# A change to a kernel

A Trainium2 kernel in raw Bass. Each change is traced through the code before it is run; then its result is given, and at the end why.

## The inputs

From the reference program:

~~~python
D_MODEL = 1024
BATCH = 1
SEQ = 256
DEPTH = 2
D_CONV = D_MODEL
CONV_GROUPS = 8
SHORT_CONV_K = 3
D_RNN = D_MODEL
RNN_HEADS = 4
RNN_HEAD_DIM = D_RNN // RNN_HEADS
RNN_CONV_K = 4
LRU_C = 8.0
N_BRANCH = 2
D_FF = 2816
D_IN = 3 * D_CONV + 2 * D_RNN + N_BRANCH * D_MODEL
SPLITS = (D_CONV, 2 * D_CONV, 3 * D_CONV, 3 * D_CONV + D_RNN, 3 * D_CONV + 2 * D_RNN)
ALPHA = (2.0 * DEPTH) ** 0.25
BETA = (8.0 * DEPTH) ** -0.25
LN_EPS = 1e-5
DEPTH_2 = 1
CHUNK = 64
QBLK = 128
EPS = 1e-6
REC_HEADS = 4
REC_DK = 128
REC_DV = 128
REC_W = REC_HEADS * REC_DV
ATT_HEADS = 8
ATT_DH = 64
ATT_W = ATT_HEADS * ATT_DH
IDX_HEADS = 8
IDX_DIM = 64
TOPK_MAX = 256
NUM_BUCKETS = 32
MAX_DISTANCE = 128
N_GROUPS = 4
EXPERTS_PER_GROUP = 4
N_EXPERTS = N_GROUPS * EXPERTS_PER_GROUP
TOP_K_EXPERTS = 2
D_EXPERT = 512
MIX_W = REC_W + ATT_W
D_IN_2 = int(sum(IN_SIZES))
IN_OFFSETS = tuple(int(o) for o in np.cumsum(IN_SIZES)[:-1])
_drawn_inputs = setup_inputs
def setup_inputs(seed=0):
    out = dict(first_inputs(seed))
    for name, value in second_inputs(seed + 1).items():
        if name != "x":
            out[name + "_2"] = value
    return out
def setup_inputs(seed=0):
    import zlib
    import numpy as np
    out = dict(_drawn_inputs(seed))
    spreads = {}
    factors = {'b_merge': 2.964,
     'rg_b': 6.037,
     'norm1_g_2': 3.137,
     'norm2_g_2': 8.0,
     'lb_logits_2': 8.0,
     'rec_out_g_2': 8.0,
     'q_norm_g_2': 8.0,
     'k_norm_g_2': 8.0,
     'idx_k_norm_g_2': 3.952,
     'idx_k_norm_b_2': 4.735,
     'attn_out_g_2': 8.0,
     'b_rg_2': 8.0,
     'b_re_2': 42.444}
    for name, (base, spread) in spreads.items():
        noise = np.random.default_rng([zlib.crc32(name.encode()), seed]).standard_normal(out[name].shape)
        drawn = base * np.exp(spread * noise) if base else spread * noise
        out[name] = __import__('jax').numpy.asarray(drawn.astype(out[name].dtype))
    for name, factor in factors.items():
        out[name] = (out[name] * factor).astype(out[name].dtype)
    return out
~~~

## The kernel

This version passes the check below. Parts that the changes do not touch are left out, as marked.

~~~python
from contextlib import ExitStack
import numpy as np
import concourse.bass as bass
from concourse import mybir
F32 = mybir.dt.float32
F32R = mybir.dt.float32r
U8 = mybir.dt.uint8
U32 = mybir.dt.uint32
I32 = mybir.dt.int32
ALU = mybir.AluOpType
ACT = mybir.ActivationFunctionType
AX_X = mybir.AxisListType.X
AX_XY = mybir.AxisListType.XY
P = 128
T = 256
TT = T // P
D = 1024
KD = D // P
DEPTH = 2
D_FF = 2816
FFN_STEPS = D_FF // 256
HEADS = 4
LN_EPS = 1e-5
RMS_EPS = 1e-6
ALPHA = (2.0 * DEPTH) ** 0.25
RING = 3
UNIT = 2048
UNITS_FFN = 3 * FFN_STEPS
UNITS_HALF = 15
UNITS_MERGE = 12
OFF_MIX = UNITS_FFN
OFF_MERGE = OFF_MIX + 2 * UNITS_HALF
OFF_FFN2 = OFF_MERGE + UNITS_MERGE
UNITS_LAYER = OFF_FFN2 + UNITS_FFN
assert UNITS_LAYER % RING == 0 and UNITS_HALF % RING == 0
ROUNDS_LAYER = UNITS_LAYER // RING
# ... lines 37 to 42 left out
LIGHT = 64
# ... lines 44 to 46 left out
SPLITS = 4
# ... lines 48 to 62 left out
BLOCK = [(q, m, width) for q in range(EXPERTS) for _, m, width in BLOCKS_OF[q]]
BLOCKS = len(BLOCK)
# ... lines 65 to 75 left out
EARLIER = [max((b for b in range(n) if BLOCK[b][1] == BLOCK[n][1]), default=None) for n in range(BLOCKS)]
FAR = BLOCKS - 2
# ... lines 78 to 84 stand in the diff
PROJ = {"x_r": 3 * D, "y_r": 4 * D, "c_gate": D, "v": 2 * D, "b_gate": 0, "g_a": 5 * D, "g_b": 6 * D}
# ... lines 86 to 99 left out
A_HEADS = 8
# ... lines 101 to 126 left out
    for before, (g, u, _) in zip(steps, steps[1:]):
# ... lines 128 to 130 left out
    units = []
    def ffn(l, f):
        w1, w2 = a["ffn_w1"][l, f], a["ffn_w2"][l, f]
        return swiglu_units((cols(w1, c), cols(w1, D_FF + c), rows(w2, c)) for c in range(0, D_FF, 256))
# ... lines 135 to 160 left out
def build(nc, t, out):
    ctx = ExitStack()
    with ctx:
# ... lines 164 to 168 left out
        whi = sb("whi", [P, RING, UNIT], F32R)
        wlo = sb("wlo", [P, RING, UNIT], F32R)
        x = sb("x_sb", [P, TT, D])
        xT = sb("xT", [P, KD, 2, T], F32R)
        xThi, xTlo = (xT[:, :, part, :] for part in range(2))
# ... lines 174 to 176 left out
        zero_w = sb("zero_w", [P, P], F32R)
# ... lines 178 to 181 left out
        spare = sb("spare", [P, 1])
        stats = sb("stats", [P, TT, 2, 6])
        mv = sb("mv", [P, TT, 2])
        std = sb("std", [P, TT, 1])
        rstd = sb("rstd", [P, TT, 1])
        var = sb("var", [P, TT, 1])
        newt = sb("newt", [P, 32])
        eps = sb("eps", [P, 2])
# ... lines 190 to 197 left out
        def bank(b, a=0, e=512):
            return ps[:, b * 512 + a:b * 512 + e]
        def banks(b, n):
            return ps[:, b * 512:(b + n) * 512]
        def halves(b, n=1):
# ... lines 203 to 209 stand in the diff
        sil = sb("sil", [P, 2, T], F32, ffn_scope)
        rest = sb("rest", [P, 2, 2, T], F32, ffn_scope)
        hid = sb("hid", [P, 2, 2, T], F32, ffn_scope)
        hhi = sb("hhi", [P, 2, 2, T], F32R, ffn_scope)
        hlo = sb("hlo", [P, 2, 2, T], F32R, ffn_scope)
# ... lines 215 to 293 left out
        before = sort2[:, 0:8, :].rearrange("p a b -> p (a b)")
# ... lines 295 to 302 left out
        slot = sb("slot", [P, TT, 2], F32, route)
# ... lines 304 to 359 left out
        rows_in = sem("rows_in")
        rows_free = sem("rows_free")
# ... lines 362 to 370 left out
        rest_done = sem("rest_done")
        gate_done = sem("gate_done")
        silu_done = sem("silu_done")
        hid_done = sem("hid_done")
        hhi_done = sem("hhi_done")
        hlo_done = sem("hlo_done")
        mv_done = sem("mv_done")
        std_done = sem("std_done")
        x_done = sem("x_done")
        xT_ps = sem("xT_ps")
        xThi_done = sem("xThi_done")
        xTlo_done = sem("xTlo_done")
# ... lines 383 to 402 left out
        mlo_done = sem("mlo_done")
# ... lines 404 to 428 left out
        def row(m, n):
# ... lines 430 to 435 stand in the diff
        def expert_hi_done(p):
# ... lines 437 to 540 left out
        def pe_block2(pe, cols_unit, tokens_unit, rows_unit, high_products, low_products, keep_busy, weights_ready):
# ... lines 542 to 547 left out
            def idle(count):
                for _ in range(count):
# ... lines 550 to 556 stand in the diff
            pe.wait_ge(ev["mod"], 2)
            idle(H1_FILL)
            pe.wait_ge(ev["mod"], 3)
            for i in range(TT):
                for b in range(2):
                    pe.wait_ge(x_done, N_H1 * 4 + (2 * i + b + 1))
                    for k in range(4 * b, 4 * b + 4):
                        last = nc.tensor.transpose(xT_banks(i)[:, k, :], cat[:, i, k * P:(k + 1) * P], eye[:, :])
                    last.then_inc(xT_ps, 1)
                if i == 0:
                    idle(H1_TURN_FILL)
            def first_in_unit():
                outs = [bank(0, 0, T), bank(0, T)]
                pe.wait_ge(xThi_done, 4 * N_H1 + 4)
# ... lines 571 to 776 left out
            def product(q, j):
# ... lines 778 to 780 left out
                for n, m, width in BLOCKS_OF[q]:
                    o = bank((G_BANK if j < 2 else U_BANK)[m])
                    for r in range(4):
# ... lines 784 to 790 left out
                        else:
                            both = light_columns(n, k)
# ... lines 793 to 795 left out
            def first_product():
                pe.wait_ge(*expert_hi_done(0))
                wh, wl = splits[0]
# ... lines 799 to 809 left out
            def turn_hidden(n):
                _, m, width = BLOCK[n]
# ... lines 812 to 820 stand in the diff
                    pe.wait_ge(silu_done, FFN_DONE + n + 1)
                    pe.wait_ge(ev["ucopy"], LIGHT_NO[n] + 1)
                    for a, rows_in_two in enumerate((gated, hide)):
# ... lines 824 to 827 left out
            def outputs(q, j):
                p = expert_unit(q, j)
                unit_split(pe, p)
# ... lines 831 to 837 stand in the diff
                    hi, lo = hT_of[m]
# ... lines 839 to 902 left out
        def act_block2(act, turn, split_xT, silu, hid_hi):
# ... lines 904 to 916 left out
            def root(dst, src, count, n, event):
                act_fn(nrm[:, dst, 0:count], nrm[:, src, 0:count], ACT.Sqrt, bias=eps[:, 1:2],
                       scale=1.0 / n).then_inc(ev[event], 1)
# ... lines 920 to 1052 left out
            def select(c, pair):
# ... lines 1054 to 1056 left out
                act_fn(xsel[:, 0, 2 * pair:2 * pair + 2, c * BATCH:(c + 1) * BATCH], src, ACT.Copy).then_inc(xThi_done, 1)
            def columns(q):
                if q == 1:
                    act.wait_ge(ev["begins"], 1)
                    act.wait_ge(xThi_done, XT_DONE + 4 * BATCHES)
                    act.wait_ge(xTlo_done, XT_DONE + 4 * BATCHES)
                for n, m, width in BLOCKS_OF[q]:
# ... lines 1064 to 1068 left out
                    act_fn(xcur(n), xsel[:, :, :, bass.ds(offset, width)], ACT.Copy).then_inc(ev["xcur"], 1)
            def gate_rows(n):
# ... lines 1071 to 1077 stand in the diff
            def up_rows(n):
                q, m, _ = BLOCK[n]
                act.wait_ge(*expert_used(expert_unit(q, 3) + 1))
# ... lines 1081 to 1087 stand in the diff
                act.wait_ge(ev["hT_ps"], n + 1)
# ... lines 1089 to 1094 left out
                act_fn(hT_of[m][0].rearrange("p f s -> p (f s)"), bank(T_BANK[m]), ACT.Copy).then_inc(hhi_done, 1)
# ... lines 1096 to 1146 left out
        def dve_block2(dve, pieces, turn, split_xT, hid_lo, refine):
# ... lines 1148 to 1639 left out
            def product_rows(n):
                q, m, width = BLOCK[n]
                gated, hide = rows_of[m]
                dve.wait_ge(*expert_used(expert_unit(q, 3) + 1))
# ... lines 1644 to 1650 stand in the diff
                _, m, width = BLOCK[n]
# ... lines 1652 to 1658 stand in the diff
                dve.wait_ge(ev["silT"], LIGHT_NO[n] + 1)
                both, product = light_hidden(m), hide[:, 0:4 * LIGHT]
                v.tensor_tensor(product, gated[:, 0:4 * LIGHT], bank(T_BANK[m], 4 * LIGHT, 8 * LIGHT),
                                ALU.mult).then_inc(hid_done, 1)
# ... lines 1663 to 1667 left out
                v.tensor_copy(both[:, 0], product).then_inc(hhi_done, 1)
                dve.drain()
                v.tensor_tensor(both[:, 1], product, both[:, 0].bitcast(F32), ALU.subtract).then_inc(hlo_done, 1)
# ... lines 1671 to 1791 left out
        def _(pe):
            def weights_ready(rnd, slot):
                pe.wait_ge(lo_done, unit_no(rnd, slot) + 1 + RING)
            def cols_unit(rnd, slot, xh, xl, outs):
                weights_ready(rnd, slot)
                for tile in range(2):
                    for k in range(KD):
                        c = k * 256 + tile * P
                        wh, wl = whi[:, slot, c:c + P], wlo[:, slot, c:c + P]
# ... lines 1801 to 1804 left out
            def wide_product(slot, tile, k, b):
                c = k * 256 + tile * P
                wh, wl = whi[:, slot, c:c + P], wlo[:, slot, c:c + P]
                both = xT[:, k].rearrange("p a t -> p (a t)")
                if k == 0:
                    nc.tensor.matmul(bank(b), wh, both, start=True, stop=False)
                    return nc.tensor.matmul(bank(b, T), wl, xThi[:, k, :], start=False, stop=False)
                nc.tensor.matmul(bank(b, T), wl, xThi[:, k, :], start=False, stop=False)
                return nc.tensor.matmul(bank(b), wh, both, start=False, stop=k == KD - 1)
            def wide_unit(rnd, slot, b):
                weights_ready(rnd, slot)
                for tile in range(2):
# ... lines 1817 to 1834 stand in the diff
                    c = k * 256 + tile * P
                    nc.tensor.matmul(out, whi[:, slot, c:c + P], xThi[:, k, :], start=start and k == 0, stop=False)
                    nc.tensor.matmul(out, wlo[:, slot, c:c + P], xThi[:, k, :], start=False, stop=False)
# ... lines 1838 to 1842 left out
            def first_half_unit(rnd, slot, outs):
# ... lines 1844 to 1846 left out
                    last = low_products(slot, tile, range(KD), outs[tile], True)
# ... lines 1848 to 1857 stand in the diff
                high_products(slot, 1, range(4), outs[1], False)
# ... lines 1859 to 1872 stand in the diff
                    o = bank(b, i * T, (i + 1) * T)
                    for k in range(KD):
                        wh, wl = whi[:, slot, k * 256:(k + 1) * 256], wlo[:, slot, k * 256:(k + 1) * 256]
# ... lines 1876 to 1880 left out
            def rows_unit(rnd, slot, hh, hl, start, stop):
                weights_ready(rnd, slot)
                for i in range(TT):
                    for k in range(2):
# ... lines 1885 to 1890 left out
                        for n in range(2):
                            c = k * D + n * 512
                            last = nc.tensor.matmul(bank(4 + 2 * i + n), lo, whi[:, slot, c:c + 512],
                                                    start=False, stop=stop and k == 1)
# ... lines 1895 to 1907 stand in the diff
                        nc.tensor.matmul(bank(4 + bank_no), h, whi[:, slot, c:c + 512], start=False, stop=False)
                        nc.tensor.matmul(bank(4 + bank_no), h, wlo[:, slot, c:c + 512], start=False, stop=False)
                        ins = nc.tensor.matmul(bank(4 + bank_no), lo, whi[:, slot, c:c + 512], start=False,
                                               stop=j == 1 and k == 1)
# ... lines 1912 to 1925 stand in the diff
                pe.wait_ge(x_done, n * 4 + (j + 1))
                for k in range(4 * b, 4 * b + 4):
                    last = nc.tensor.transpose(stream_banks(i)[:, k, :], x[:, i, k * P:(k + 1) * P], eye[:, :])
                last.then_inc(xT_ps, 1)
            def open_sums():
# ... lines 1931 to 1937 stand in the diff
                else:
                    first_unit(*at(base, 0), n)
                wide_unit(*at(base, 1), 2)
                if f == 0:
                    pe.wait_ge(setup_dve, 2)
                open_sums()
# ... lines 1944 to 1953 stand in the diff
                    for s in range(2):
                        down_proj(base + 2 * i, 4 + 3 * s, s, f * FFN_STEPS + 2 * i + s + 1)
                        gate_up(base + 2 * i, 5 + 3 * s, f * FFN_STEPS + 2 * i + s + 2)
# ... lines 1957 to 1963 stand in the diff
                                     stop=True)
            def very_first_unit():
                for half in range(2):
                    pe.wait_ge(xTlo_done, 2 * half + 2)
# ... lines 1968 to 1983 left out
            for j in range(4):
                turn_piece(0, j)
# ... lines 1986 to 1993 stand in the diff
                    for u, unit in enumerate(HALF):
# ... lines 1995 to 2009 left out
                        for gt in range(2):
                            for a in range(2):
                                for jt in range(2):
                                    o = halves(4, 4)[:, gt * 4 + a * 2 + jt, :]
                                    for k in range(2):
                                        c = ((gt * 2 + a) * 2 + k) * 256 + jt * P
                                        wh, wl = whi[:, slot, c:c + P], wlo[:, slot, c:c + P]
# ... lines 2017 to 2021 left out
                for i, (kind, q) in enumerate(MERGE):
# ... lines 2023 to 2030 left out
                    elif q < 2:
                        pe.wait_ge(mlo_done, l * 4 + q + 1)
# ... lines 2033 to 2043 stand in the diff
            act_fn = nc.scalar.activation
            def split(rnd, slot, first=False):
# ... lines 2046 to 2048 left out
                act_fn(whi[:, slot, :], raw[:, slot, :], ACT.Copy).then_inc(hi_done, 1)
            def turn(base, o):
                split(*at(base, o + RING))
            def split_xT(n):
                for i in range(TT):
                    for b in range(2):
# ... lines 2055 to 2079 stand in the diff
                act_fn(lbt[:, 3:5, :], lbt[:, 1:3, :], ACT.Exp).then_inc(setup_act, 1)
                act_fn(csil[:, :], cvec[:, 0, :], ACT.Tanh, scale=0.5).then_inc(setup_act, 1)
            def ffn(base, f):
                rest_of(0, base, 0)
                turn(base, 0)
# ... lines 2085 to 2104 stand in the diff
            for slot in range(1, RING):
                split(0, slot, first=True)
# ... lines 2107 to 2114 stand in the diff
                    g = l * 2 + hf
                    act.wait_ge(half_start, g + 1)
                    act.wait_ge(yblo_done, g + 1)
                    for u, (name, a) in enumerate(HALF):
# ... lines 2119 to 2139 left out
                        if name == "x_r":
# ... lines 2141 to 2143 left out
                            for jt in range(2):
                                c = 2 * a + jt
                                ins = act_fn(xc[:, c, :], xrp[:, jt, 0:T], ACT.Identity,
                                             bias=now[:, V_RCB, c:c + 1], scale=now[:, V_RC, c:c + 1])
# ... lines 2148 to 2152 left out
                        elif name == "c_gate":
                            act.wait_ge(cv_part, hd + 1)
                            act_fn(zpad[:, :, 2:], src, ACT.Copy).then_inc(free, 1)
                        elif name == "v" and a == 1:
                            act.wait_ge(yb_done, g + 1)
                            act_fn(ybhi[:, bass.ds(hf * 4, 4), :], gel[:, :, :], ACT.Copy).then_inc(ybhi_done, 1)
                        elif name == "b_gate":
                            act.wait_ge(cv_done, hd + 1)
                            act_fn(yahi[:, kt, :], cv[:, :, :], ACT.Copy).then_inc(yahi_done, 1)
                        elif name in ("g_a", "g_b"):
                            dst, vec = (ga, V_BM) if name == "g_a" else (gb, V_BM + 1)
                            for jt in range(2):
                                c = 2 * a + jt
                                ins = act_fn(dst[:, bass.ds(hf * 4 + c, 1), :].rearrange("p o t -> p (o t)"),
                                             src[:, jt, :], ACT.Tanh, bias=now[:, vec, c:c + 1], scale=0.5)
# ... lines 2168 to 2186 stand in the diff
            v = nc.vector
            def refine(r, root, var, t):
# ... lines 2189 to 2198 left out
            def split(rnd, slot):
                dve.wait_ge(hi_done, unit_no(rnd, slot) + 1)
                v.tensor_tensor(wlo[:, slot, :], raw[:, slot, :], whi[:, slot, :].bitcast(F32),
                                ALU.subtract).then_inc(lo_done, 1)
            def turn(base, o):
                split(*at(base, o + RING))
            def split_xT(n):
                for i in range(TT):
                    for b in range(2):
                        dve.wait_ge(xThi_done, n * 4 + (2 * i + b + 1))
                        ks, sl = slice(4 * b, 4 * b + 4), slice(i * P, (i + 1) * P)
                        v.tensor_tensor(xTlo[:, ks, sl], xT_banks(i)[:, ks, :], xThi[:, ks, sl].bitcast(F32),
                                        ALU.subtract).then_inc(xTlo_done, 1)
            def stream_lo(n, j):
                i, b = PIECES[j]
                dve.wait_ge(xThi_done, n * 4 + (j + 1))
# ... lines 2215 to 2221 stand in the diff
                dve.drain()
                dve.wait_ge(silu_done, count)
                v.scalar_tensor_tensor(hid[:, par], sil[:, :, :], 0.5, hid[:, par], ALU.mult, ALU.mult).then_inc(hid_done, 1)
            def gate_sum(count):
# ... lines 2226 to 2233 stand in the diff
            def norm(n, units, then):
                def summed(i, h):
                    cs = slice(512 * h, 512 * h + 512)
                    if (i, h) == (1, 1):
                        dve.wait_ge(used, units)
# ... lines 2239 to 2243 left out
                def moments(i):
                    dve.drain()
                    return v.bn_aggr(mv[:, i, :], stats[:, i, :, :].rearrange("p a b -> p (a b)"))
                def centred(i, h):
                    cs = slice(512 * h, 512 * h + 512)
                    return v.scalar_tensor_tensor(x[:, i, cs], x[:, i, cs], mv[:, i, 0:1], lnrow[:, 0, cs], ALU.subtract, ALU.mult)
# ... lines 2250 to 2299 stand in the diff
                v.memset(tick[:, :], 0.0).then_inc(rows_free, 1)
            def ada_piece(l, piece, parity, before):
                dve.drain()
                dve.wait_ge(ada_in[parity], l * (16 * ADA_PIECES // 2) + before * 16 + 16)
                part = mod[:, bass.ds(piece * 512, 512)]
# ... lines 2305 to 2308 left out
                v.memset(tick[:, :], 0.0).then_inc(ada_used, 1)
# ... lines 2310 to 2320 stand in the diff
                    gate_sum(f * FFN_STEPS + 2 * i + s + 2)
# ... lines 2322 to 2339 stand in the diff
                if piece is not None:
                    ada_piece(l, piece, piece % 2, piece // 2)
# ... lines 2342 to 2576 left out
~~~

## The check

Each version is built for the chip and then run in the instruction-level simulator with its race detector on. The run must end, and the outputs must be finite and agree with the reference within bounds. A version can fail by a data race, a semaphore race, a deadlock, NaN or inf, wrong values, a read of memory that it has not written, or a refusal by the build. The simulator fills memory that was never written with NaN and refuses most reads of bytes that still belong to an earlier tile. The race detector takes semaphore waits and drains, with what follows from them, as order. Queue order serves between TensorE's matmuls and transposes, except in the row-tile case below; on another engine it does not order a compute instruction's write after an earlier compute instruction's read, whatever the distance. It also counts as data races, when nothing orders them, two engines on one PSUM bank and 32-partition quadrant, reads included; two matmuls from different row tiles of one tiling mode into one bank and quadrant; and two Pool instructions in which different Q7 cores both read or both write the same 16 partitions, the cores being counted from each operand's start partition. A wait on an engine's compute instruction covers its earlier compute instructions. Most reads of SBUF or PSUM bytes last written under another tensor's name are refused, padding included.

## Change 1, to the kernel above

~~~diff
--- before.py
+++ after.py
@@ -78,7 +78,7 @@
 FAR_SLOT = ROW_OF[FAR]
 FAR_BANKS = [5, 6, 7, 0]
 GATHER_BANKS = [(5, 6, 7), (2, 3, 4)]
-NORM_FILL, MERGE_FILL, H1_FILL, H1_TURN_FILL, H2_FILL, TURN_FILL = 20, 18, 25, 8, 17, 5
+MIX_FILL, TILE_FILL, H1_FILL, H1_TURN_FILL, H2_FILL, TURN_FILL = 10, 4, 25, 8, 17, 5
 PICK_FILL, PLACE_FILL, FIRST_FILL = 20, 16, 8
 COLD_FILL, START_FILL = 14, 12
 V_SC, V_RC, V_RCB, V_BM, V_RGB, V_A, NVEC = 0, 3, 7, 8, 10, 12, 13
@@ -203,7 +203,7 @@
             return banks(b, n).rearrange("p (c t) -> p c t", t=T)
         def stream_banks(i):
             return banks(4 + 2 * i, 2).rearrange("p (k t) -> p k t", t=P)
-        PIECES = [(0, 0), (1, 0), (0, 1), (1, 1)]
+        PIECES = [(0, 0), (0, 1), (1, 0), (1, 1)]
         def xT_banks(i):
             return banks(2 * i, 2).rearrange("p (k t) -> p k t", t=P)
         ffn_scope = ExitStack()
@@ -430,6 +430,7 @@
             return m[:, n * D:(n + 1) * D]
         AV_BANK = [6, 0]
         FFN_DONE = DEPTH * 2 * FFN_STEPS
+        HID_DONE = DEPTH * 2 * (FFN_STEPS + 1)
         XT_DONE = 4 * (N_H2 + 1)
         def expert_used(n):
             return used, UNITS + n
@@ -550,7 +551,7 @@
                     mm(bank(4), zero_w[:, :], zero_w[:, :].unsqueeze(1).to_broadcast([P, 4, P]), start=True, stop=True)
             pe.wait_ge(ada_used, ADA_PIECES * DEPTH)
             mod_sums(0, 0)
-            pe.wait_ge(mv_done, 3 * DEPTH)
+            pe.wait_ge(mv_done, 3 * DEPTH * TT)
             mod_sums(1, 4)
             pe.wait_ge(ev["mod"], 1)
             mod_sums(2, 0)
@@ -812,9 +813,9 @@
                 o = bank(T_BANK[m])
                 gated, hide = rows_of[m]
                 if EARLIER[n] is not None:
-                    pe.wait_ge(hlo_done, FFN_DONE + EARLIER[n] + 1)
+                    pe.wait_ge(hlo_done, HID_DONE + EARLIER[n] + 1)
                 if width == SLOTS:
-                    pe.wait_ge(hid_done, FFN_DONE + n + 1)
+                    pe.wait_ge(hid_done, HID_DONE + n + 1)
                     for f in range(4):
                         last = nc.tensor.transpose(o[:, f * P:(f + 1) * P], hide[:, f * P:(f + 1) * P], eye[:, :])
                 else:
@@ -831,7 +832,7 @@
                 wh, wl = splits[p % SPLITS]
                 for n, m, width in BLOCKS_OF[q]:
                     if j == 4:
-                        pe.wait_ge(hlo_done, FFN_DONE + n + 1)
+                        pe.wait_ge(hlo_done, HID_DONE + n + 1)
                         if m == 0 and n >= 1:
                             pe.wait_ge(ev["y_left"], n)
                             pe.wait_ge(ev["y_right"], n)
@@ -1071,7 +1072,7 @@
                 q, m, width = BLOCK[n]
                 act.wait_ge(*expert_used(expert_unit(q, 1) + 1))
                 if EARLIER[n] is not None:
-                    act.wait_ge(hid_done, FFN_DONE + EARLIER[n] + 1)
+                    act.wait_ge(hid_done, HID_DONE + EARLIER[n] + 1)
                 elif m == 0:
                     act.wait_ge(ev["oneh0"], 2)
                 act_fn(rows_of[m][0], bank(G_BANK[m]), ACT.Silu if width == SLOTS else ACT.Copy).then_inc(silu_done, 1)
@@ -1081,7 +1082,7 @@
                 if EARLIER[n] is not None:
                     act.wait_ge(ev["hT_ps"], EARLIER[n] + 1)
                     if BLOCK[EARLIER[n]][2] == LIGHT:
-                        act.wait_ge(hlo_done, FFN_DONE + EARLIER[n] + 1)
+                        act.wait_ge(hlo_done, HID_DONE + EARLIER[n] + 1)
                 act_fn(rows_of[m][1], bank(U_BANK[m]), ACT.Copy).then_inc(ev["ucopy"], 1)
             def turned_hidden(n):
                 _, m, width = BLOCK[n]
@@ -1644,7 +1645,7 @@
                 if EARLIER[n] is not None:
                     dve.wait_ge(ev["hT_ps"], EARLIER[n] + 1)
                     if BLOCK[EARLIER[n]][2] == LIGHT:
-                        dve.wait_ge(hlo_done, FFN_DONE + EARLIER[n] + 1)
+                        dve.wait_ge(hlo_done, HID_DONE + EARLIER[n] + 1)
                 dve.wait_ge(silu_done, FFN_DONE + n + 1)
                 v.tensor_tensor(hide, gated, bank(U_BANK[m]), ALU.mult).then_inc(hid_done, 1)
             def turned_hidden(n):
@@ -1652,7 +1653,7 @@
                 hi, lo = hT_of[m]
                 gated, hide = rows_of[m]
                 if width == SLOTS:
-                    dve.wait_ge(hhi_done, FFN_DONE + n + 1)
+                    dve.wait_ge(hhi_done, HID_DONE + n + 1)
                     v.tensor_tensor(lo.rearrange("p f s -> p (f s)"), bank(T_BANK[m]),
                                     hi.rearrange("p f s -> p (f s)").bitcast(F32), ALU.subtract).then_inc(hlo_done, 1)
                     return
@@ -1817,18 +1818,30 @@
                     for k in range(KD):
                         last = wide_product(slot, tile, k, b + tile)
                 last.then_inc(used, 1)
+            def tile_product(slot, tile, k, b, i):
+                c = k * 256 + tile * P
+                wh, wl = whi[:, slot, c:c + P], wlo[:, slot, c:c + P]
+                sl = slice(i * P, (i + 1) * P)
+                both = bank(b).rearrange("p (a t) -> p a t", t=T)[:, :, sl]
+                low = bank(b, T + i * P, T + (i + 1) * P)
+                if k == 0:
+                    nc.tensor.matmul(both, wh, xT[:, k, :, sl], start=True, stop=False)
+                    return nc.tensor.matmul(low, wl, xThi[:, k, sl], start=False, stop=False)
+                nc.tensor.matmul(low, wl, xThi[:, k, sl], start=False, stop=False)
+                return nc.tensor.matmul(both, wh, xT[:, k, :, sl], start=False, stop=k == KD - 1)
             def first_unit(rnd, slot, n):
-                for j in range(3):
-                    turn_piece(n, j)
-                for half in range(2):
-                    pe.wait_ge(xTlo_done, n * 4 + (2 * half + 2))
-                    if half == 0:
-                        weights_ready(rnd, slot)
-                    for tile in range(2):
-                        for k in range(4 * half, 4 * half + 4):
-                            last = wide_product(slot, tile, k, tile)
-                        if (half, tile) == (0, 0):
-                            turn_piece(n, 3)
+                turn_piece(n, 1)
+                weights_ready(rnd, slot)
+                for i in range(TT):
+                    if i == 1:
+                        keep_busy(TILE_FILL)
+                        turn_piece(n, 2)
+                        turn_piece(n, 3)
+                    for half in range(2):
+                        pe.wait_ge(xTlo_done, n * 4 + (2 * i + half + 1))
+                        for tile in range(2):
+                            for k in range(4 * half, 4 * half + 4):
+                                last = tile_product(slot, tile, k, tile, i)
                 last.then_inc(used, 1)
             def high_products(slot, tile, ks, out, start):
                 for k in ks:
@@ -1848,10 +1861,11 @@
                 last.then_inc(used, 1)
             def first_turned_unit(rnd, slot, b, n):
                 outs = [bank(b, 0, T), bank(b, T)]
-                nc.tensor.matmul(bank(b), zero_w[:, :], xT[:, 0].rearrange("p a t -> p (a t)"), start=True, stop=False)
-                for j in range(3):
-                    turn_piece(n, j)
-                pe.wait_ge(xThi_done, n * 4 + 2)
+                nc.tensor.matmul(bank(b), zero_w[:, :], zero_w[:, :].unsqueeze(1).to_broadcast([P, 4, P]), start=True, stop=False)
+                turn_piece(n, 1)
+                keep_busy(MIX_FILL)
+                turn_piece(n, 2)
+                pe.wait_ge(xThi_done, n * 4 + 3)
                 weights_ready(rnd, slot)
                 high_products(slot, 0, range(4), outs[0], False)
                 turn_piece(n, 3)
@@ -1859,14 +1873,15 @@
                 pe.wait_ge(xThi_done, n * 4 + 4)
                 for tile in range(2):
                     high_products(slot, tile, range(4, KD), outs[tile], False)
-                pe.wait_ge(xTlo_done, n * 4 + 2)
+                pe.wait_ge(xTlo_done, n * 4 + 3)
                 low_products(slot, 0, range(4), outs[0], False)
                 pe.wait_ge(xTlo_done, n * 4 + 4)
                 low_products(slot, 0, range(4, KD), outs[0], False)
                 low_products(slot, 1, range(KD), outs[1], True).then_inc(used, 1)
             def keep_busy(count):
                 for _ in range(count):
-                    nc.tensor.matmul(bank(3), zero_w[:, :], xT[:, 0].rearrange("p a t -> p (a t)"), start=True, stop=True)
+                    nc.tensor.matmul(bank(3), zero_w[:, :], zero_w[:, :].unsqueeze(1).to_broadcast([P, 4, P]), start=True,
+                                     stop=True)
             def tokens_unit(rnd, slot, xh, xl, b):
                 weights_ready(rnd, slot)
                 for i in range(TT):
@@ -1895,13 +1910,13 @@
                     if stop and i == 0:
                         last.then_inc(y0_done, 1)
                 last.then_inc(used, 1)
-            def last_rows(units, parts, before, third_first):
+            def last_rows(units, parts, before, n):
                 def part(j, bank_no):
                     (rnd, slot), (hh, hl) = units[j], parts[j]
                     i, n = bank_no // 2, bank_no % 2
-                    if bank_no == 0:
+                    if bank_no % 2 == 0:
                         weights_ready(rnd, slot)
-                        pe.wait_ge(*before[j])
+                        pe.wait_ge(*before[j][i])
                     for k in range(2):
                         h, lo = hh[:, k, i * P:(i + 1) * P], hl[:, k, i * P:(i + 1) * P]
                         c = k * D + n * 512
@@ -1912,14 +1927,13 @@
                     return ins
                 part(0, 0)
                 part(0, 1)
-                if third_first:
-                    part(0, 2)
                 part(1, 0).then_inc(y0_done, 1)
                 part(1, 1).then_inc(y0_done, 1)
-                if not third_first:
-                    part(0, 2)
+                part(0, 2)
                 part(1, 2).then_inc(y0_done, 1)
                 part(0, 3).then_inc(used, 1)
+                if n is not None:
+                    turn_piece(n, 0)
                 part(1, 3).then_inc(used, 1)
             def turn_piece(n, j):
                 i, b = PIECES[j]
@@ -1931,7 +1945,7 @@
                 for b in range(4, 8):
                     nc.tensor.matmul(bank(b), zero_w[:, :], xT[:, 0].rearrange("p a t -> p (a t)"),
                                      start=True, stop=False)
-            def ffn(base, f, n):
+            def ffn(base, f, n, after):
                 if f == 0:
                     very_first_unit()
                     turn_constants()
@@ -1944,10 +1958,10 @@
                 def gate_up(rnd, o, count):
                     pe.wait_ge(gate_done, count)
                     wide_unit(*at(rnd, o), 0)
-                    pe.wait_ge(hid_done, count)
+                    pe.wait_ge(hid_done, count + f)
                     wide_unit(*at(rnd, o + 1), 2)
                 def down_proj(rnd, o, par, count):
-                    pe.wait_ge(hlo_done, count)
+                    pe.wait_ge(hlo_done, count + f)
                     rows_unit(*at(rnd, o), hhi[:, par], hlo[:, par], False, False)
                 gate_up(base, 2, f * FFN_STEPS + 1)
                 with pe.Fori(0, FFN_STEPS // 2 - 1) as i:
@@ -1957,7 +1971,9 @@
                 down_proj(base, UNITS_FFN - 5, 0, (f + 1) * FFN_STEPS - 2)
                 gate_up(base, UNITS_FFN - 4, (f + 1) * FFN_STEPS - 1)
                 last_rows([at(base, UNITS_FFN - 2), at(base, UNITS_FFN - 1)], [(hhi[:, 1], hlo[:, 1]), (hhi[:, 0], hlo[:, 0])],
-                          [(hlo_done, (f + 1) * FFN_STEPS - 1), (hlo_done, (f + 1) * FFN_STEPS)], True)
+                          [[(hlo_done, f * (FFN_STEPS + 1) + FFN_STEPS - 1)] * TT,
+                           [(hlo_done, (f + 1) * (FFN_STEPS + 1) - TT + i + 1) for i in range(TT)]],
+                          after)
             def warm_up(count):
                 for _ in range(count):
                     nc.tensor.matmul(bank(3), zero_w[:, :], zero_w[:, :].unsqueeze(1).to_broadcast([P, 4, P]), start=True,
@@ -1986,8 +2002,7 @@
             warm_up(START_FILL)
             for l in range(DEPTH):
                 lay = l * ROUNDS_LAYER
-                ffn(lay, l * 2, l * 3)
-                keep_busy(NORM_FILL)
+                ffn(lay, l * 2, l * 3, l * 3 + 1)
                 for hf in range(2):
                     base = lay + OFF_MIX // RING + hf * (UNITS_HALF // RING)
                     g = l * 2 + hf
@@ -2033,11 +2048,8 @@
                         rows_unit(*at(base, i), xThi[:, 2 * q:2 * q + 2], xTlo[:, 2 * q:2 * q + 2], q == 0, False)
                 last_rows([at(base, UNITS_MERGE - 2), at(base, UNITS_MERGE - 1)],
                           [(xThi[:, 2 * q:2 * q + 2], xTlo[:, 2 * q:2 * q + 2]) for q in (2, 3)],
-                          [(mlo_done, l * 4 + 3), (mlo_done, l * 4 + 4)], False)
-                keep_busy(MERGE_FILL)
-                ffn(lay + OFF_FFN2 // RING, l * 2 + 1, l * 3 + 2)
-                if l < DEPTH - 1:
-                    keep_busy(NORM_FILL)
+                          [[(mlo_done, l * 4 + 3)] * TT, [(mlo_done, l * 4 + 4)] * TT], l * 3 + 2)
+                ffn(lay + OFF_FFN2 // RING, l * 2 + 1, l * 3 + 2, l * 3 + 3 if l < DEPTH - 1 else None)
             pe_block2(pe, cols_unit, tokens_unit, rows_unit, high_products, low_products, keep_busy, weights_ready)
         @block.scalar
         def _(act):
@@ -2055,25 +2067,36 @@
                         act.wait_ge(xT_ps, n * 4 + (2 * i + b + 1))
                         ks = slice(4 * b, 4 * b + 4)
                         act_fn(xThi[:, ks, i * P:(i + 1) * P], xT_banks(i)[:, ks, :], ACT.Copy).then_inc(xThi_done, 1)
-            def split_stream(n):
-                for j, (i, b) in enumerate(PIECES):
-                    act.wait_ge(xT_ps, n * 4 + (j + 1))
-                    ks = slice(4 * b, 4 * b + 4)
-                    act_fn(xThi[:, ks, i * P:(i + 1) * P], stream_banks(i)[:, ks, :], ACT.Copy).then_inc(xThi_done, 1)
+            def split_piece(n, j):
+                i, b = PIECES[j]
+                act.wait_ge(xT_ps, n * 4 + (j + 1))
+                ks = slice(4 * b, 4 * b + 4)
+                act_fn(xThi[:, ks, i * P:(i + 1) * P], stream_banks(i)[:, ks, :], ACT.Copy).then_inc(xThi_done, 1)
+            def split_stream(n, base, o):
+                norm_root(n - 1, 0)
+                split_piece(n, 0)
+                split_piece(n, 1)
+                turn(base, o)
+                norm_root(n - 1, 1)
+                split_piece(n, 2)
+                split_piece(n, 3)
             def rest_of(u, base, o):
                 act.wait_ge(used, unit_no(*at(base, o)) + 1)
                 src = banks(2 * u, 2).rearrange("p (c part t) -> p c part t", part=2, t=T)[:, :, 1, :]
                 act_fn(rest[:, u], src, ACT.Copy).then_inc(rest_done, 1)
+            def hid_hi_tile(par, count, f, i):
+                act.wait_ge(hid_done, count + f + i)
+                sl = slice(i * P, (i + 1) * P)
+                act_fn(hhi[:, par, :, sl], hid[:, par, :, sl], ACT.Copy).then_inc(hhi_done, 1)
             def silu(count):
                 act.wait_ge(gate_done, count)
                 act_fn(sil[:, :, :], sil[:, :, :], ACT.Silu).then_inc(silu_done, 1)
-            def hid_hi(par, count):
-                act.wait_ge(hid_done, count)
+            def hid_hi(par, count, f):
+                act.wait_ge(hid_done, count + f)
                 act_fn(hhi[:, par], hid[:, par], ACT.Copy).then_inc(hhi_done, 1)
-            def norm(n):
-                act_fn(spare[:, :], eps[:, 0:1], ACT.Sqrt)
-                act.wait_ge(mv_done, n + 1)
-                act_fn(std[:, :, 0], mv[:, :, 1], ACT.Sqrt, bias=eps[:, 0:1]).then_inc(std_done, 1)
+            def norm_root(n, i):
+                act.wait_ge(mv_done, n * TT + i + 1)
+                act_fn(std[:, i, :], mv[:, i, 1:2], ACT.Sqrt, bias=eps[:, 0:1]).then_inc(std_done, 1)
             def setup_functions():
                 act.wait_ge(setup_dve, 3)
                 act_fn(spt[:, 1, :], spt[:, 0, :], ACT.Exp, scale=-1.0).then_inc(setup_act, 1)
@@ -2085,20 +2108,33 @@
                 silu(f * FFN_STEPS + 1)
                 rest_of(1, base, 1)
                 turn(base, 1)
-                hid_hi(0, f * FFN_STEPS + 1)
+                hid_hi(0, f * FFN_STEPS + 1, f)
                 if f == 0:
                     setup_functions()
-                with act.Fori(0, FFN_STEPS // 2) as i:
+                def step(i, s):
+                    o, par = 2 + 3 * s, 1 - s
+                    rest_of(0, base + 2 * i, o)
+                    turn(base + 2 * i, o)
+                    silu(f * FFN_STEPS + 2 * i + s + 2)
+                    rest_of(1, base + 2 * i, o + 1)
+                    turn(base + 2 * i, o + 1)
+                    hid_hi(par, f * FFN_STEPS + 2 * i + s + 2, f)
+                    turn(base + 2 * i, o + 2)
+                with act.Fori(0, FFN_STEPS // 2 - 1) as i:
                     for s in range(2):
-                        o, par = 2 + 3 * s, 1 - s
-                        rest_of(0, base + 2 * i, o)
-                        turn(base + 2 * i, o)
-                        silu(f * FFN_STEPS + 2 * i + s + 2)
-                        rest_of(1, base + 2 * i, o + 1)
-                        turn(base + 2 * i, o + 1)
-                        hid_hi(par, f * FFN_STEPS + 2 * i + s + 2)
-                        turn(base + 2 * i, o + 2)
-            split_stream(0)
+                        step(i, s)
+                step(FFN_STEPS // 2 - 1, 0)
+                count = (f + 1) * FFN_STEPS
+                rest_of(0, base, UNITS_FFN - 4)
+                turn(base, UNITS_FFN - 4)
+                silu(count)
+                rest_of(1, base, UNITS_FFN - 3)
+                for i in range(TT):
+                    hid_hi_tile(0, count, f, i)
+                act_fn(spare[:, :], eps[:, 0:1], ACT.Sqrt)
+                turn(base, UNITS_FFN - 3)
+            for j in range(4):
+                split_piece(0, j)
             act.wait_ge(loaded[0], 16)
             act_fn(whi[:, 0, 0:D], raw[:, 0, 0:D], ACT.Copy).then_inc(first_hi, 1)
             act_fn(whi[:, 0, D:], raw[:, 0, D:], ACT.Copy).then_inc(hi_done, 1)
@@ -2107,8 +2143,7 @@
             for l in range(DEPTH):
                 lay = l * ROUNDS_LAYER
                 ffn(lay, l * 2)
-                norm(l * 3)
-                split_stream(l * 3 + 1)
+                split_stream(l * 3 + 1, lay, UNITS_FFN - 2)
                 turn(lay, UNITS_FFN - 1)
                 with act.Fori(0, 2) as hf:
                     base = lay + OFF_MIX // RING + hf * (UNITS_HALF // RING)
@@ -2168,19 +2203,22 @@
                             ins.then_inc(free, 1)
                 base = lay + OFF_MERGE // RING
                 for i, (kind, q) in enumerate(MERGE):
-                    if i < UNITS_MERGE - 1:
+                    if i < UNITS_MERGE - 2:
                         turn(base, i)
                     if kind == "rnn":
                         act.wait_ge(m_done, l * 4 + q + 1)
                         act_fn(xThi[:, 2 * q:2 * q + 2, :], ga[:, 2 * q:2 * q + 2, :], ACT.Copy, scale=0.5).then_inc(mhi_done, 1)
-                norm(l * 3 + 1)
-                split_stream(l * 3 + 2)
+                act_fn(spare[:, :], eps[:, 0:1], ACT.Sqrt)
+                split_stream(l * 3 + 2, base, UNITS_MERGE - 2)
                 turn(base, UNITS_MERGE - 1)
                 ffn(lay + OFF_FFN2 // RING, l * 2 + 1)
-                norm(l * 3 + 2)
                 if l < DEPTH - 1:
-                    split_stream(l * 3 + 3)
+                    split_stream(l * 3 + 3, lay + OFF_FFN2 // RING, UNITS_FFN - 2)
                     turn(lay + OFF_FFN2 // RING, UNITS_FFN - 1)
+                else:
+                    norm_root(l * 3 + 2, 0)
+                    turn(lay + OFF_FFN2 // RING, UNITS_FFN - 2)
+                    norm_root(l * 3 + 2, 1)
             act_block2(act, turn, split_xT, silu, hid_hi)
         @block.vector
         def _(dve):
@@ -2215,7 +2253,7 @@
                 ks, sl = slice(4 * b, 4 * b + 4), slice(i * P, (i + 1) * P)
                 v.tensor_tensor(xTlo[:, ks, sl], stream_banks(i)[:, ks, :], xThi[:, ks, sl].bitcast(F32),
                                 ALU.subtract).then_inc(xTlo_done, 1)
-            def hidden(par, count):
+            def hidden(par, count, f):
                 dve.wait_ge(rest_done, 2 * count)
                 high = banks(2, 2).rearrange("p (c part t) -> p c part t", part=2, t=T)[:, :, 0, :]
                 v.tensor_tensor(hid[:, par], high, rest[:, 1], ALU.add)
@@ -2226,8 +2264,8 @@
                 dve.wait_ge(rest_done, 2 * count - 1)
                 high = banks(0, 2).rearrange("p (c part t) -> p c part t", part=2, t=T)[:, :, 0, :]
                 v.tensor_tensor(sil[:, :, :], high, rest[:, 0], ALU.add).then_inc(gate_done, 1)
-            def hid_lo(par, count):
-                dve.wait_ge(hhi_done, count)
+            def hid_lo(par, count, f):
+                dve.wait_ge(hhi_done, count + f)
                 v.tensor_tensor(hlo[:, par], hid[:, par], hhi[:, par].bitcast(F32), ALU.subtract).then_inc(hlo_done, 1)
             def pieces(i):
                 return [slice(0, D)] if i == 0 else [slice(0, 512), slice(512, D)]
@@ -2250,50 +2288,46 @@
                 def scaled(i, h):
                     cs = slice(512 * h, 512 * h + 512)
                     return v.scalar_tensor_tensor(x[:, i, cs], x[:, i, cs], rstd[:, i, 0:1], lnrow[:, 1, cs], ALU.mult, ALU.add)
+                def root(i):
+                    dve.wait_ge(std_done, n * TT + i + 1)
+                    v.reciprocal(rstd[:, i, :], std[:, i, :])
+                    dve.drain()
+                    v.tensor_scalar(newt[:, i:i + 1], rstd[:, i, :], rstd[:, i, 0:1], var[:, i, 0:1], ALU.mult, ALU.mult)
+                    dve.drain()
+                    v.scalar_tensor_tensor(rstd[:, i, :], newt[:, i:i + 1], 1.5, rstd[:, i, :], ALU.add, ALU.mult)
+                    dve.drain()
+                def normed(i):
+                    moments(i).then_inc(mv_done, 1)
+                    dve.drain()
+                    v.tensor_scalar(var[:, i, :], mv[:, i, 1:2], LN_EPS, -0.5, ALU.add, ALU.mult)
+                    if i == 0:
+                        dve.wait_ge(rows_in, n * 32 + 32)
+                    centred(i, 0)
+                    last = centred(i, 1)
+                    if (then, i) == ("block2", 1):
+                        last.then_inc(rows_free, 1)
+                    root(i)
+                    for h in range(2):
+                        ins = scaled(i, h)
+                        if then != "block2":
+                            ins.then_inc(x_done, 1)
                 summed(0, 0)
                 summed(0, 1)
-                moments(0)
-                dve.drain()
-                dve.wait_ge(rows_in, n * 32 + 32)
-                centred(0, 0)
-                centred(0, 1)
+                normed(0)
                 summed(1, 0)
+                if then == "ffn":
+                    stream_lo(n + 1, 0)
                 summed(1, 1)
-                moments(1).then_inc(mv_done, 1)
-                dve.drain()
-                v.tensor_scalar(var[:, :, 0], mv[:, :, 1], LN_EPS, -0.5, ALU.add, ALU.mult)
-                centred(1, 0)
-                dve.drain()
-                dve.wait_ge(std_done, n + 1)
-                v.reciprocal(rstd[:, :, 0], std[:, :, 0])
-                dve.drain()
-                for i in range(TT):
-                    v.tensor_scalar(newt[:, i:i + 1], rstd[:, i, :], rstd[:, i, 0:1], var[:, i, 0:1], ALU.mult, ALU.mult)
-                dve.drain()
-                v.scalar_tensor_tensor(rstd[:, :, 0], newt[:, 0:TT], 1.5, rstd[:, :, 0], ALU.add, ALU.mult)
-                dve.drain()
+                if then == "ffn":
+                    stream_lo(n + 1, 1)
+                normed(1)
                 if then == "block2":
-                    scaled(0, 0)
-                    scaled(0, 1)
-                    centred(1, 1).then_inc(rows_free, 1)
-                    dve.drain()
-                    scaled(1, 0)
-                    scaled(1, 1)
+                    dve.drain()
                     for i in range(TT):
                         for h in range(2):
                             v.bn_stats(stats[:, i, h, :], x[:, i, 512 * h:512 * h + 512])
                         dve.drain()
                     return
-                def piece(j):
-                    scaled(*PIECES[j]).then_inc(x_done, 1)
-                for j in range(3):
-                    piece(j)
-                if then == "ffn":
-                    stream_lo(n + 1, 0)
-                    stream_lo(n + 1, 1)
-                centred(1, 1)
-                dve.drain()
-                piece(3)
                 for j in range(2 if then == "ffn" else 0, 4):
                     stream_lo(n + 1, j)
                 dve.drain()
@@ -2310,11 +2344,40 @@
             def ffn(base, f, peeled=0, beside=None):
                 gate_sum(f * FFN_STEPS + 1)
                 turn(base, 0)
-                hidden(0, f * FFN_STEPS + 1)
-                hid_lo(0, f * FFN_STEPS + 1)
+                hidden(0, f * FFN_STEPS + 1, f)
+                hid_lo(0, f * FFN_STEPS + 1, f)
                 if peeled:
                     beside(0, False)
                     beside(0, True)
+                def last_step(alone):
+                    count = (f + 1) * FFN_STEPS
+                    turn(base, UNITS_FFN - 5)
+                    gate_sum(count)
+                    turn(base, UNITS_FFN - 4)
+                    if not alone:
+                        beside(FFN_STEPS - 1, False)
+                    high = banks(2, 2).rearrange("p (c part t) -> p c part t", part=2, t=T)[:, :, 0, :]
+                    def tile_hidden(i):
+                        sl = slice(i * P, (i + 1) * P)
+                        if i == 0:
+                            dve.wait_ge(rest_done, 2 * count)
+                            dve.wait_ge(silu_done, count)
+                        v.tensor_tensor(hid[:, 0, :, sl], high[:, :, sl], rest[:, 1, :, sl], ALU.add)
+                        dve.drain()
+                        v.scalar_tensor_tensor(hid[:, 0, :, sl], sil[:, :, sl], 0.5, hid[:, 0, :, sl], ALU.mult,
+                                               ALU.mult).then_inc(hid_done, 1)
+                    def tile_lo(i):
+                        sl = slice(i * P, (i + 1) * P)
+                        dve.wait_ge(hhi_done, count + f + i)
+                        v.tensor_tensor(hlo[:, 0, :, sl], hid[:, 0, :, sl], hhi[:, 0, :, sl].bitcast(F32),
+                                        ALU.subtract).then_inc(hlo_done, 1)
+                    tile_hidden(0)
+                    tile_hidden(1)
+                    tile_lo(0)
+                    tile_lo(1)
+                    if not alone:
+                        beside(FFN_STEPS - 1, True)
+                    turn(base, UNITS_FFN - 3)
                 def step(i, s, alone):
                     o, par = 2 + 3 * s, 1 - s
                     turn(base + 2 * i, o - 1)
@@ -2322,18 +2385,23 @@
                     turn(base + 2 * i, o)
                     if not alone:
                         beside(2 * i + s + 1, False)
-                    hidden(par, f * FFN_STEPS + 2 * i + s + 2)
-                    hid_lo(par, f * FFN_STEPS + 2 * i + s + 2)
+                    hidden(par, f * FFN_STEPS + 2 * i + s + 2, f)
+                    hid_lo(par, f * FFN_STEPS + 2 * i + s + 2, f)
                     if not alone:
                         beside(2 * i + s + 1, True)
                     turn(base + 2 * i, o + 1)
                 for i in range(peeled):
                     for s in range(2):
-                        step(i, s, False)
+                        if (i, s) == (FFN_STEPS // 2 - 1, 1):
+                            last_step(False)
+                        else:
+                            step(i, s, False)
                 if peeled < FFN_STEPS // 2:
-                    with dve.Fori(peeled, FFN_STEPS // 2) as i:
+                    with dve.Fori(peeled, FFN_STEPS // 2 - 1) as i:
                         for s in range(2):
                             step(i, s, True)
+                    step(FFN_STEPS // 2 - 1, 0, True)
+                    last_step(True)
             def ada_pieces(l, step, late):
                 first, second = ADA_STEPS[step]
                 piece = second if late else first
~~~

### Trace

1. The hunks in order:
   - Two fill constants are replaced by `MIX_FILL` and `TILE_FILL`, with new values. `PIECES` becomes (0,0),(0,1),(1,0),(1,1). `HID_DONE` = 4·12 = 48 is added.
   - The PE wait on `mv_done` becomes 3·DEPTH·TT = 12.
   - The expert-block waits on `hid_done`, `hhi_done` and `hlo_done` take base `HID_DONE`.
   - PE: new `tile_product`, and `first_unit` goes token tile by token tile (banks 0, 1, fill in bank 3). `first_turned_unit` is reordered. `keep_busy` reads only `zero_w`.
   - `last_rows` gets per-tile waits and puts `turn_piece(n, 0)` (bank 4) before `part(1, 3)` (bank 7). `ffn` waits gain `+ f`.
   - ACT: `split_piece`, `split_stream` and `norm_root` per tile, `hid_hi_tile`, the last FFN step peeled, and the turn of the last-but-one unit moved behind piece 1.
   - DVE: norm per tile (`mv`, `var`, `std`, `rstd`, `newt`), and `last_step` with two `hid` and two `hlo` halves.

2. Semaphore totals. FFN_STEPS = 11. Each FFN gives 10 whole-step increments plus two tile increments, so 12 on each of `hid_done`, `hhi_done`, `hlo_done`.
   - Step 1 of FFN f waits `f*11+1+f` = 12f+1, which is right.
   - The last `gate_up` waits (f+1)·11−1+f = 12f+10, step 10.
   - `hid_hi_tile` waits 12f+11 and 12f+12.
   - `last_rows` waits 12f+10 for part 0, then `(f+1)*12 - TT + i + 1` = 12f+11 and 12f+12.
   - After four FFNs the total is 48 = `HID_DONE`.
   - `silu_done` still moves 11 times per FFN, so the retained `silu_done, FFN_DONE + n + 1` is right.

3. Does peeling lose a unit? ACT's trip i=4, s=0 turns offsets 26, 27, 28 (28 = UNITS_FFN−5). The tail turns 29 and 30. `split_stream` turns 31 and the caller 32. DVE `last_step` turns 28, 29, 30, as the old trip did. `par` for s=1 is 0, matching `hid[:, 0]` and `hhi[:, 0]`. In the last layer's else branch 31 is turned between the roots. None is lost.

4. Tile halves on DVE. `tile_hidden` adds, drains, multiplies, and increments. `tile_lo(i)` waits for ACT's `hhi_done`, and ACT waited for `hid_done`.
   - The overwrite of `hid[:, 0]` follows step 9's `hid_lo`; step 10's `hidden` has a drain between.
   - ACT's overwrite of `hhi[:, 0]` follows PE's `down_proj(base, UNITS_FFN - 5, 0, ...)`, because `rest_of(1, base, UNITS_FFN - 3)` waits `used` of a later PE unit. Closed.

5. Norm with tile 0 first. `moments(0)` drains, writes `mv[0]` and increments `mv_done` to 2n+1. ACT waits `n * TT + i + 1` and writes `std[0]`. DVE waits `std_done` 2n+1. Every same-engine read after write (`mv` to `var`, `rstd` to `newt`, `newt` to `rstd`, `rstd` to `scaled`) has a drain; `var` and `x` are covered by the drain after `reciprocal`. `norm_root` rewrites `std[i]` only after a later `mv_done`, which follows drains behind the old `reciprocal`. `x_done` rises in the order (0,0),(0,1),(1,0),(1,1), the new `PIECES`. For "block2", the early `rows_free` still leaves only `scaled(1, *)` reads of `lnrow[:, 1]` behind it, as in the old order.

6. Is there a cycle around `turn_piece(n, 0)` inside `last_rows`? PE needs `x_done` 4n+1. DVE needs `y0_done` 1 and 2, given by `part(1, 0)` and `part(1, 1)` earlier, and ACT's `norm_root(n-1, 0)`. ACT reaches that after `turn(..., UNITS_FFN - 3)`, whose slot PE has already left. DVE's `stream_lo(n + 1, 0)` needs `split_piece(n, 0)`, which needs this same transpose. `summed(1, 1)` needs `part(1, 3)`, which PE runs next. No cycle in the printed lines.

7. Does DVE wait for the moved turn before the norm? Outside the last layer's else branch, ACT now splits the unit behind UNITS_FFN−2 or UNITS_MERGE−2 only after `split_piece(n, 1)`, which needs `x_done`. If DVE called that turn ahead of `norm`, it would hang. The DVE main sequence is left out. Printed DVE `ffn` ends at UNITS_FFN−3, so no printed line puts the turn ahead. PE needs only the unit behind UNITS−3 for `weights_ready` in `first_unit`; for FFN boundaries that is turned before the norm.

8. PSUM traffic. `turn_piece(n, 0)` writes bank 4 after `summed(0, 0)` read it, ordered by `x_done`. Piece 1 writes bank 5 likewise; pieces 2 and 3 write banks 6 and 7 after `x_done` 4n+3, behind `summed(1, 1)`. ACT reads bank 4 while PE accumulates in bank 7: different banks. `open_sums` rewrites 4 to 7 only after `xTlo_done` 4n+4. Bank 3 fills follow the last `hlo_done` wait in an FFN; after the merge the old code filled bank 3 at nearly the same point.

9. `has_written` in `tile_product`. For i=1, k=0 `start=True` clears the whole bank's bits. The Trainium skill, PSUM page, states that bits, not data, are cleared. Tile 0's sums finished all eight k earlier, so nothing more adds to columns 0:128 or 256:384. The `low` product at k=0 follows `both`, whose write set the bits of its columns, so it adds. The moving operand is [P, 2, 128] and the output two runs of 128 in one bank: legal. Waits 4n+1..4n+4 match (tile, half). In `first_turned_unit`, k 0..3 over both tiles needs pieces 0 and 2, and the waits are 4n+3.

10. Overwriting merge operands. The last merge part reads `xThi[:, 6:8, P:2P]` after `turn_piece(n, 0)` is issued. Piece 0 writes k 0..3, tokens 0:128: disjoint. Its earlier readers, the q=0 and q=1 units, precede the transpose on PE, and `xT_ps` covers them. Piece 1 writes k 4..7 only after a transpose behind `part(1, 3)`. `keep_busy` no longer reads `xT`, so the fill cannot race with the splits.

11. `very_first_unit` keeps `pe.wait_ge(xTlo_done, 2 * half + 2)`. With the new order, value 2 covers only token tile 0. If the hidden body multiplies k 0..3 for all 256 tokens, does piece 2 race? On ACT, `first_hi` now follows `for j in range(4): split_piece(0, j)`, as it followed `split_stream(0)`. A PE wait on `first_hi` would cover all four high pieces. A wait on the first low weights would cover the low pieces if DVE makes them after its four `stream_lo` calls. DVE's first low weights depend on `first_hi`, itself behind all high pieces, so that order is natural; the body is left out.

12. Signatures: `hid_hi` and `hid_lo` now need `f` and are passed to the block-2 functions, whose calls, if any, are left out. The printed expert code makes its own `hhi` and `hlo`. `part`'s local `n` does not disturb `last_rows`' `n`.

13. Weighing: no printed line gives a certain fault. The riskiest new access is piece 0's split over `xThi` during the last merge part, closed by the disjoint k range and the `xT_ps` wait. What remains is the first unit's two-piece wait (a data race if unmasked) and the hidden DVE turn order (a hang). The forecast is that it passes.

Verdict before the run: it passes the check (chance of passing: 73 in 100).

### Result

The version passed the check. It also gave the right result on a Trainium2 chip.

## Why change 1 passed

A near version failed with a data race:

~~~text
RaceCondition: Single-core race (core 0)
WRITE(xT) without proper synchronization with prior op READ(xT) which is PE instruction #1033, but this WRITE is only synchronized with PE instructions through #1015.
Prior Instruction I-1850 :  PE Matmult out=[dt.float32@ps_set+1536:[[4096, 128], [1, 512]]] in=[dt.float32r@xT_set:[[4096, 128], [1, 512]], dt.float32r@zero_w_set:[[128, 128], [1, 128]]] start_tensor_calc=True stop_tensor_calc=True tile_size=(128, 128) tile_position=(0, 0) 
[cut]
~~~

From that version to this one:

~~~diff
--- before.py
+++ after.py
@@ -1862,5 +1862,5 @@
             def first_turned_unit(rnd, slot, b, n):
                 outs = [bank(b, 0, T), bank(b, T)]
-                nc.tensor.matmul(bank(b), zero_w[:, :], xT[:, 0].rearrange("p a t -> p (a t)"), start=True, stop=False)
+                nc.tensor.matmul(bank(b), zero_w[:, :], zero_w[:, :].unsqueeze(1).to_broadcast([P, 4, P]), start=True, stop=False)
                 turn_piece(n, 1)
                 keep_busy(MIX_FILL)
@@ -1881,5 +1881,6 @@
             def keep_busy(count):
                 for _ in range(count):
-                    nc.tensor.matmul(bank(3), zero_w[:, :], xT[:, 0].rearrange("p a t -> p (a t)"), start=True, stop=True)
+                    nc.tensor.matmul(bank(3), zero_w[:, :], zero_w[:, :].unsqueeze(1).to_broadcast([P, 4, P]), start=True,
+                                     stop=True)
             def tokens_unit(rnd, slot, xh, xl, b):
                 weights_ready(rnd, slot)
~~~

The change moves `turn_piece(n, 0)` into `last_rows`, ahead of `part(1, 3)`, and `first_turned_unit` later runs `keep_busy(MIX_FILL)`. ACT's `split_piece(n, 0)` waits only for `xT_ps` at n·4+1, then writes `xThi[:, 0:4, 0:P]`. DVE's `stream_lo` then writes the same range of `xTlo`. Neither waits for the later fills.

In the near version each fill reads `xT[:, 0]`, both parts and all tokens. The message names such a read: PE instruction #1033, output offset 1536 = 3·512, which is bank 3, with start and stop both True. That is `keep_busy`, likely the `MIX_FILL` call. The write is ordered with PE only through #1015. Its engine is not named; piece 0's split on ACT or DVE is likely. The `TILE_FILL` call is covered: earlier `xTlo_done` waits finish piece 0, and `turn_piece(n, 2)` follows the fills.

This version streams `zero_w[:, :].unsqueeze(1).to_broadcast([P, 4, P])`, so no fill touches `xT`. The opening matmul of `first_turned_unit` had the same exposure and gets the same operand; no run shows that pair alone (not run). The deciding rule comes from the check and the message: a write needs synchronisation with an earlier read on another engine, and the wait must cover that read.

The trace in hindsight. The forecast was right. Step 10 decided it: "`keep_busy` no longer reads `xT`, so the fill cannot race with the splits." It did not treat the opening matmul of `first_turned_unit`, which had the same `xT[:, 0]` read. Steps 7, 11 and 12 rested on left-out lines; step 11's order for the low weights was a guess, and step 6's `y0_done` waits are also unprinted. The pass settles, for the checker, the first unit's race doubt and the hang doubt over the DVE turn order; the chip run only shows a right result.

To carry over. When a transpose is hoisted so that splits may start earlier, check every later PE read of the split's destination, dummy fill matmuls included, against the semaphore count that the split waits for.
